# A change to a kernel

A Trainium2 kernel in raw Bass. Each change is traced through the code before it is run; then its result is given, and at the end why.

## The inputs

From the reference program:

~~~python
D_MODEL = 1024
BATCH = 1
SEQ = 256
DEPTH = 1
DEC_BATCH = 8
DEC_SEQ = 4
PAST_LEN = 256
PAGE_SIZE = 128
HEAD_DIM = 64
GROUP_WIDTH = D_MODEL // 2
GROUP_HEADS = GROUP_WIDTH // HEAD_DIM
N_KV_HEADS = 2 * GROUP_HEADS
MOBA_BLOCK = 256
MOBA_TOP_K = 3
Q_BLOCK = 128
ROPE_THETA = 10000.0
N_MEM = 256
MEM_HEADS = 4
MEM_HEAD_DIM = D_MODEL // MEM_HEADS
MEM_WIDTH = MEM_HEADS * MEM_HEAD_DIM
N_EXPERTS = 32
TOP_K = 4
D_FF = D_MODEL
SWIGLU_LIMIT = 7.0
SWIGLU_ALPHA = 1.702
EXPERT_BLOCK = 128
DEEPNORM_ALPHA = (2 * DEPTH) ** 0.25
DEEPNORM_BETA = (8 * DEPTH) ** -0.25
LN_EPS = 1e-5
RMS_EPS = 1e-6
ATT_SCALE = HEAD_DIM ** -0.5
F32 = jnp.float32
kernel_name = 'moba_stickbreak_hybrid_decode_step'
_drawn_inputs = setup_inputs
def setup_inputs(seed: int = 0) -> dict:
    key = jax.random.key(seed)
    ks = jax.random.split(key, 32)
    def nrm(i, shape, scale):
        return jax.random.normal(ks[i], shape, F32) * scale
    n_pages = PAST_LEN // PAGE_SIZE
    n_used = DEC_BATCH * n_pages
    n_phys = n_used + max(1, n_used // 4)
    page_table = jax.random.permutation(ks[0], n_phys)[:n_used].reshape(DEC_BATCH, n_pages).astype(jnp.int32)
    L, D, GW, E, F = DEPTH, D_MODEL, GROUP_WIDTH, N_EXPERTS, D_FF
    return {
        'x_prompt': nrm(1, (BATCH, SEQ, D), 1.0),
        'x_sample': nrm(2, (DEC_BATCH, DEC_SEQ, D), 1.0),
        'mem_prompt': nrm(3, (BATCH, N_MEM, D), 1.0),
        'cache_k': nrm(4, (L, n_phys, PAGE_SIZE, N_KV_HEADS, HEAD_DIM), 1.0),
        'cache_v': nrm(5, (L, n_phys, PAGE_SIZE, N_KV_HEADS, HEAD_DIM), 1.0),
        'cache_mem_k': nrm(6, (L, DEC_BATCH, N_MEM, MEM_HEADS, MEM_HEAD_DIM), 1.0),
        'cache_mem_v': nrm(7, (L, DEC_BATCH, N_MEM, MEM_HEADS, MEM_HEAD_DIM), 1.0),
        'page_table': page_table,
        'w_in': nrm(8, (L, D, 6 * GW), D ** -0.5),
        'g_moba': 1.0 + nrm(9, (L, GW), 0.02),
        'g_sb': 1.0 + nrm(10, (L, GW), 0.02),
        'w_out': nrm(11, (L, 2 * GW, D), (2 * GW) ** -0.5 * DEEPNORM_BETA),
        'ln1_g': 1.0 + nrm(12, (L, D), 0.02),
        'ln1_b': nrm(13, (L, D), 0.02),
        'w_mq': nrm(14, (L, D, MEM_WIDTH), D ** -0.5),
        'w_mkv': nrm(15, (L, D, 2 * MEM_WIDTH), D ** -0.5),
        'w_mo': nrm(16, (L, MEM_WIDTH, D), MEM_WIDTH ** -0.5 * DEEPNORM_BETA),
        'ln2_g': 1.0 + nrm(17, (L, D), 0.02),
        'ln2_b': nrm(18, (L, D), 0.02),
        'w_router': nrm(19, (L, D, E), D ** -0.5),
        'b_router': nrm(20, (L, E), 0.01),
        'w_gu': nrm(21, (L, E, D, 2 * F), D ** -0.5),
        'b_gu': nrm(22, (L, E, 2 * F), 0.02),
        'w_down': nrm(23, (L, E, F, D), F ** -0.5 * DEEPNORM_BETA),
        'b_down': nrm(24, (L, E, D), 0.02),
        'ln3_g': 1.0 + nrm(25, (L, D), 0.02),
        'ln3_b': nrm(26, (L, D), 0.02),
    }
def setup_inputs(seed=0):
    import zlib
    import numpy as np
    out = dict(_drawn_inputs(seed))
    spreads = {}
    factors = {'g_moba': 8.354,
     'g_sb': 3.744,
     'b_gu': 8.0,
     'b_down': 6.235,
     'ln3_g': 7.882,
     'ln3_b': 7.864,
     'b_router': 3.424}
    for name, (base, spread) in spreads.items():
        noise = np.random.default_rng([zlib.crc32(name.encode()), seed]).standard_normal(out[name].shape)
        drawn = base * np.exp(spread * noise) if base else spread * noise
        out[name] = __import__('jax').numpy.asarray(drawn.astype(out[name].dtype))
    for name, factor in factors.items():
        out[name] = (out[name] * factor).astype(out[name].dtype)
    return out
~~~

## The kernel

This version passes the check below. Parts that the changes do not touch are left out, as marked.

~~~python
from contextlib import ExitStack
import concourse.bass as bass
from concourse import mybir
F32 = mybir.dt.float32
BF16 = mybir.dt.bfloat16
I32 = mybir.dt.int32
U32 = mybir.dt.uint32
ALU = mybir.AluOpType
ACT = mybir.ActivationFunctionType
AX = mybir.AxisListType.X
P = 128
D = 1024
KB = D // P
# ... lines 14 to 16 left out
T = NPT + NS
# ... lines 18 to 21 left out
HD = 64
# ... lines 23 to 27 left out
ALPHA = 2.0 ** 0.25
LN_EPS, RMS_EPS = 1e-5, 1e-6
NE = 32
TOPK = 4
CAP = 32
REPS = P // CAP
MORE = 8
MAX_BLOCKS = 4 * T // CAP + NE
LIMIT, SW_ALPHA = 7.0, 1.702
# ... lines 37 to 39 left out
FIRST = 2
GROUP = 5
SLOT = 2048
LATE = 4
KEEP = 12240
EARLY = 6
WIDE = 9
# ... lines 47 to 53 stand in the diff
SUMS = (("tri", 128), ("one", 128), ("one1024", 128))
_at = 0
for _name, _n in RESIDENT + TABLES + SUMS:
    CONST[_name] = (_at, _n)
    _at += _n
TABLES_AT, SUMS_AT = CONST["cos"][0], CONST["tri"][0]
CONST_W = _at
def const_table():
    import numpy as np
    c = np.zeros((P, CONST_W), np.float32)
    def put(name, a):
        at, n = CONST[name]
        c[: a.shape[0], at:at + n] = a
# ... lines 67 to 94 left out
    put("eye4", np.tile(np.eye(32), (4, 1)))
    put("steps", CAP * np.arange(MORE + 2)[None, :].repeat(P, 0))
    rest = NE - FIRST
    odd = list(range(1, rest, 2))
# ... lines 99 to 105 stand in the diff
    items += [("w", "k", i) for i in range(4)] + [("w", "q", i) for i in range(4)] + [("w", "v", i) for i in range(3)]
    items += [("mem",), ("w", "v", 3)] + [item for i in range(3) for item in (("w", "mv", i), ("ck", i))]
# ... lines 108 to 117 left out
def build(nc, A, O):
    ctx = ExitStack()
    with ctx:
        def sb(name, shape, dt=F32):
            return ctx.enter_context(nc.sbuf_tensor(name, shape, dt))
        def sem(name):
            return ctx.enter_context(nc.semaphore(name))
        ring = sb("ring", [P, ALL * SLOT])
        keep = sb("keep", [P, KEEP])
        bank = [ctx.enter_context(nc.psum_tensor(f"bank{i}", [P, 512], F32)) for i in range(8)]
        RESIDENT_AT = 11008
        TABLES_IN, SUMS_IN = EARLY * SLOT, LAST_SLOT * SLOT + 1600
        def C(name, a=0, b=None, rows=P):
            at, n = CONST[name]
            home, at = ((keep, RESIDENT_AT + at) if at < TABLES_AT else (ring, TABLES_IN + at - TABLES_AT) if at < SUMS_AT
                        else (ring, SUMS_IN + at - SUMS_AT))
            return home[0:rows, at + a:at + (n if b is None else b)]
        def carve(base, at, *shape):
            n = 1
            for s in shape:
                n *= s
            v = base[:, at:at + n]
            if len(shape) == 2:
                v = v.rearrange("p (a b) -> p a b", a=shape[0])
            elif len(shape) == 3:
                v = v.rearrange("p (a b c) -> p a b c", a=shape[0], b=shape[1])
            return v
# ... lines 145 to 186 left out
        L0 = LAST_SLOT * SLOT
# ... lines 188 to 200 left out
        nxf = ring[:, L0 + 504:L0 + 536]
        REST = NE - FIRST
        expert_id, key_base = ring[0:NE, L0 + 536:L0 + 537], ring[0:NE, L0 + 540:L0 + 540 + REST]
        key = ring[0:NE, L0 + 572:L0 + 572 + REST]
        own_s, cmp_s = ring[0:NE, L0 + 604:L0 + 604 + REST], ring[0:NE, L0 + 636:L0 + 636 + REST]
# ... lines 206 to 219 stand in the diff
        rankm = carve(keep, 7584, 3, NE)
        gate_s = carve(keep, 7680, 256)
# ... lines 222 to 232 stand in the diff
        lgs = keep[:, 8448:8448 + T]
        bgu = keep[0:96, 9984:9984 + 1024].bitcast(BF16)
        R0 = RESIDENT_AT + TABLES_AT
        gpick = carve(keep, R0, 3, P)
        w_router = carve(keep, R0, KB, NE)
        small = keep[:, R0 + 384:R0 + 416]
        eps_small = keep[:, R0 + 416:R0 + 419]
        vec = keep[:, R0 + 420:R0 + 460]
# ... lines 241 to 249 stand in the diff
        tables_in = sem("tables_in")
        vec_in = sem("vec_in")
# ... lines 252 to 256 left out
        chunk_used = sem("chunk_used")
# ... lines 258 to 261 left out
        pool_step = sem("pool_step")
        zeroed = sem("zeroed")
        eps_ready = sem("eps_ready")
        var_ready = sem("var_ready")
        rstd_ready = sem("rstd_ready")
# ... lines 267 to 272 stand in the diff
        out_read = [sem(f"out_read{i}") for i in range(2)]
        s_stick = sem("s_stick")
        centered = sem("centered")
        rms_done = sem("rms_done")
        moe_dve = sem("moe_dve")
# ... lines 278 to 298 left out
        late_in = sem("late_in")
# ... lines 300 to 304 left out
        first_picked = sem("first_picked")
        seated = sem("seated")
        order_full = sem("order_full")
        order_read = sem("order_read")
        bias_used = sem("bias_used")
# ... lines 310 to 316 stand in the diff
        picked = sem("picked")
        token_full = sem("token_full")
        gather_read = sem("gather_read")
        gather_turned = sem("gather_turned")
# ... lines 321 to 326 stand in the diff
        act_turned = sem("act_turned")
        actT_ready = sem("actT_ready")
        sel_turned = sem("sel_turned")
        selT_ready = sem("selT_ready")
        down_done = sem("down_done")
        y_ready = sem("y_ready")
        comb = sem("comb")
        added = sem("added")
# ... lines 335 to 367 left out
        def place_sample_out(eng, copy, quad, g):
# ... lines 369 to 371 left out
            for hh in range(2):
                rows = slice(HD * hh, HD * hh + HD)
# ... lines 374 to 393 left out
        COMB_BANK = (4, 5, 6, 7)
        LAST_BANK = (COMB_BANK, (0, 1, 3, 2))
        def quarter(ap, j):
            return ap.rearrange("p (g n) -> p g n", g=2)[:, :, 256 * j:256 * j + 256]
        def eps_col(eps, rows=P):
# ... lines 399 to 440 left out
        def _(pe):
# ... lines 442 to 450 left out
            def turn_blocks(name, pieces):
                ps, full = open_fill(name)
                at = 0
                for src in pieces:
                    rows, cols = src.shape[0], src.shape[1]
# ... lines 456 to 508 left out
            def score(p):
# ... lines 510 to 514 left out
                for q0, n_keys, at in ((0, P, 0), (P, 256, P)):
                    for hh in range(2):
                        rows = slice(HD * hh, HD * hh + HD)
# ... lines 518 to 679 left out
            def part_sum(ps, src, m, n):
                rows = slice(32 * (m % 4), 32 * (m % 4) + 32)
# ... lines 682 to 695 left out
            def norm_parts(n, kind):
# ... lines 697 to 699 left out
                for m0 in (0, 4):
# ... lines 701 to 705 left out
                    if n == 1:
                        for m in range(m0, m0 + 4):
                            rows = slice(32 * (m % 4), 32 * (m % 4) + 32)
# ... lines 709 to 886 left out
            pe.sem_inc(x2_used, 1)
            pe.sem_inc(picked, 1)
            pe.sem_inc(bias_used, 1)
            pe.wait_ge(moe_ready, 1)
# ... lines 891 to 899 stand in the diff
                combine_samples(2)
                for c in range(2):
                    for j in range(REPS):
# ... lines 903 to 908 stand in the diff
                    for j in range(REPS):
                        if LAST_BANK[c][j] == 2:
                            pe.wait_ge(added, n * 5 + 2)
# ... lines 912 to 945 stand in the diff
            def chunk_arrived(turn, at, j):
                i = CHUNKS_E * at + j
                uses = GROUP * CHUNKS_E // ALL
                pe.wait_ge(slot_in[i % ALL], turn * (16 * uses) + 16 * (i // ALL + 1))
                return chunk_slot(i)
            def expert_block(turn, at):
                n = pe.snap(blocks_done)
                pe.wait_ge(bias_ready, n + 1)
                for j in range(REPS):
                    last = pe.matmul(bank[1][CAP * j:CAP * j + CAP, :], ebias[0:96, :], quarter(bgu, j), start=True, stop=False)
                last.then_inc(bias_used, 1)
                pe.wait_ge(xg_ready, n + 1)
                for k in range(KB):
# ... lines 959 to 962 left out
                    if k < KB - 1:
                        last.then_inc(chunk_used, 1)
                last.then_inc(gu_done, 1)
# ... lines 966 to 971 stand in the diff
                pe.wait_ge(act_ready, n + 1)
                for i in range(2):
                    last = pe.transpose(bank[1][:, P * i:P * i + P], act_s[:, P * i:P * i + P], C("ident"))
                last.then_inc(act_turned, 1)
                pe.wait_ge(gates_picked, n + 1)
                turn_sel().then_inc(sel_turned, 1)
                turn_gathered(n + 1)
                pe.wait_ge(added, n * 5 + 2)
                pe.wait_ge(actT_ready, n + 1)
                for i in range(4):
# ... lines 982 to 987 left out
                    if i < 3:
                        last.then_inc(chunk_used, 1)
                last.then_inc(down_done, 1)
                pe.reg_add(blocks_done, blocks_done, 1)
            def expert(turn, at, place):
# ... lines 993 to 1000 stand in the diff
                for q in range(GROUP):
                    expert(turn, FIRST + q, turn * GROUP + FIRST + q)
            n = pe.snap(blocks_done)
            pe.wait_ge(y_ready, n + 1)
            pe.wait_ge(selT_ready, n + 1)
            pe.wait_ge(added, n * 5 + 1)
            combine_last(n)
        @block.sync
        def _(sp):
            sp.dma_start(C("ident"), A["consts"][:, 0:P]).then_inc(const_in, 16)
# ... lines 1011 to 1114 left out
        def _(pool):
            done = [0]
            def step(ins):
                done[0] += 1
                ins.then_inc(pool_step, 1)
            def settle():
                pool.wait_ge(pool_step, done[0])
            rows = [("g_moba", 0, 4), ("g_sb", 4, 4), ("ln1_g", 8, 8), ("ln1_b", 16, 8), ("ln2_g", 24, 8), ("ln2_b", 32, 8)]
# ... lines 1123 to 1184 left out
            pool.tensor_copy(tri16, C("tri")).then_inc(zeroed, 1)
            pool.tensor_copy(one16, C("one")).then_inc(zeroed, 1)
            pool.tensor_copy(tri4.rearrange("p (j n) -> p j n", j=REPS),
                             C("tri", 0, NS, NS).unsqueeze(1).broadcast_to([NS, REPS, NS])).then_inc(zeroed, 1)
# ... lines 1189 to 1191 left out
                step(pool.tensor_copy(ebias_src[32 * i:32 * i + 32, :], C("eye4", 0, 32)[32 * i:32 * i + 32, :]))
                settle()
            pool.sem_inc(moe_ready, 1)
            await_fill(pool, ("sq part", 1))
            for j in range(REPS):
                pool.dma_start(y_s[NE * j:NE * j + NE, :], A["b_down"][0][:, 256 * j:256 * j + 256]).then_inc(late_in, 16)
            pool.wait_ge(mean_ready, 2)
            mean_pair = mean_s.unsqueeze(1).broadcast_to([P, 2, T])
            for h in (2, 3):
                y = yT[:, 2 * h:2 * h + 2, :]
                pool.tensor_tensor(y, y, mean_pair, ALU.subtract).then_inc(centered, 1)
            pool.wait_ge(route_ready, 2)
            blocks_done = pool.alloc_register("pool_blocks")
            pool.reg_mov(blocks_done, 0)
# ... lines 1206 to 1241 stand in the diff
            expert_block(pool.value_load(order[0:1, NE - 1:NE], min_val=0, max_val=NE - 1), 0)
            pool.wait_ge(ln3_in, 16 * (2 + 2 * REPS))
            pool.wait_ge(fin_norm, 1)
            pool.tensor_tensor(acc[:, 0, 0:512], acc[:, 0, 0:512], ln3[:, 0, 0:512], ALU.mult).then_inc(fin_pool, 1)
            pool.wait_ge(fin_pool, 1)
            pool.tensor_tensor(acc[:, 0, 0:512], acc[:, 0, 0:512], ln3[:, 1, 0:512], ALU.add).then_inc(fin_pool, 1)
# ... lines 1248 to 1251 left out
        def _(act):
            done, exps, sticks = [0], [0], [0]
            def step(ins):
                done[0] += 1
                ins.then_inc(act_step, 1)
            def settle():
                act.wait_ge(act_step, done[0])
            def copy(out, in_, scale=1.0):
                return act.activation(out, in_, ACT.Copy, scale=scale)
# ... lines 1261 to 1432 left out
            def layer_norm(n, kind, out, gamma, beta, mid, between):
# ... lines 1434 to 1445 left out
                for m in range(KB):
                    act.wait_ge(norm_mul, 4 * n + m // 2 + 1)
                    act.activation(out[:, m, :], yT[:, m, :], ACT.Identity, bias=vec[:, beta + m:beta + m + 1],
                                   scale=vec[:, gamma + m:gamma + m + 1]).then_inc(norm_done, 1)
# ... lines 1450 to 1504 left out
            def token_tile(n, whole, samples, scale):
# ... lines 1506 to 1508 left out
                if c < 2:
                    return copy(whole[:, c, 512 * h:512 * h + 512], ps[:, :], scale)
                return copy(samples, ps[:, 0:256], scale)
            for n in range(len(TOKEN_TILES)):
# ... lines 1513 to 1526 stand in the diff
                last = token_tile(n, tok, tok2, 1.0)
            last.then_inc(y_ready, 1)
            act.wait_ge(route_ready, 2)
            def expert_block():
# ... lines 1531 to 1546 stand in the diff
                act.wait_ge(fin_var, i)
                act.activation(small[:, 24 + c:25 + c], small[:, 24 + c:25 + c], ACT.Sqrt).then_inc(fin_root, 1)
            final_root(1, 0)
            act.wait_ge(fin_scale, 1)
            for h in range(2):
                x = acc[:, 0, 512 * h:512 * h + 512]
                act.activation(x, x, ACT.Identity, bias=small[:, 28:29], scale=small[:, 24:25]).then_inc(fin_norm, 1)
# ... lines 1554 to 1556 left out
            for j in range(REPS):
                act.dma_start(O["y_sample"][:, 256 * j:256 * j + 256], acc2[NS * j:NS * j + NS, :]).then_inc(y_stored, 16)
        @block.vector
        def _(dve):
            done, fronts, exps, logs = [0], [0], [0], [0]
            def step(ins):
                done[0] += 1
                ins.then_inc(dve_step, 1)
            def settle():
                dve.wait_ge(dve_step, done[0])
# ... lines 1567 to 1637 left out
                    step(dve.tensor_tensor_scan(out[:, a:b][:, ::-1], src, C("zero").broadcast_to([P, b - a]), 0.0, ALU.add, ALU.add))
# ... lines 1639 to 1868 left out
            step(dve.tensor_scalar(key_base, C("iota", FIRST, NE, NE), -1.0, 64.0, ALU.mult, ALU.add))
# ... lines 1870 to 1872 left out
            dve.tensor_tensor(lgs, ps[:, 0:T], rstd, ALU.mult).then_inc(read_sem(("lg part",)), 1)
# ... lines 1874 to 1876 left out
                step(dve.tensor_tensor_scan(sum_row[:, 0:n], row, C("zero", rows=1).broadcast_to([1, n]), 0.0, ALU.add, ALU.add))
# ... lines 1878 to 1885 left out
            dve.tensor_scalar(small[:, 0:3], top[:, :, 0:1].rearrange("p c a -> p (c a)"), -1.0, None, ALU.mult).then_inc(router_go, 1)
# ... lines 1887 to 1891 left out
            step(dve.tensor_tensor(eq, C("iota", 0, NE).unsqueeze(1).broadcast_to([P, 3 * TOPK, NE]),
                                   topf.unsqueeze(2).broadcast_to([P, 3 * TOPK, NE]), ALU.is_equal))
# ... lines 1894 to 1903 left out
            dve.tensor_tensor(over, ps[0:NE, 96:128].unsqueeze(2).broadcast_to([NE, NE, MORE]),
                              C("steps", 1, MORE + 1, NE).unsqueeze(1).broadcast_to([NE, NE, MORE]), ALU.is_gt).then_inc(read_sem(("rank",)), 1)
            await_read(dve, ("rank",))
            settle()
            step(dve.tensor_reduce(nxf[0:NE, :], over, AX, ALU.add))
            settle()
# ... lines 1910 to 1923 stand in the diff
            settle()
            step(dve.tensor_tensor(own_s, C("ident", FIRST, NE, NE), key, ALU.mult))
            step(dve.tensor_reduce(own_count, count_s, AX, ALU.add))
# ... lines 1927 to 1933 left out
            dve.tensor_scalar(seat_s, C("seat", 0, REST, NE), place, None, ALU.is_equal).then_inc(seated, 1)
# ... lines 1935 to 1945 left out
            step(dve.scalar_tensor_tensor(gpick[:, 2, :].rearrange("p (j e) -> p j e", j=REPS),
                                          C("diag4").rearrange("p (j e) -> p j e", j=REPS), 0.0,
                                          gates[:, 2, :].unsqueeze(1).broadcast_to([P, REPS, NE]), ALU.is_ge, ALU.mult))
            settle()
            dve.sem_inc(gates_ready, 1)
            ps = bank[1]
# ... lines 1952 to 1958 stand in the diff
            running_sum(nblk_row, NE)
            settle()
            step(copy(before_at[0:1, :], sum_row))
            settle()
# ... lines 1963 to 1980 stand in the diff
                for i in range(5):
                    dve.wait_ge(comb, n * 5 + i + 1)
                    add_output(i)
            def expert_block():
                n = dve.snap(blocks_done)
                dve.wait_ge(gu_done, n + 1)
                dve.tensor_scalar(gate_s, bank[1][:, 0:256], LIMIT, None, ALU.min).then_inc(sig_in, 1)
                dve.tensor_scalar(up_s, bank[1][:, 256:512], LIMIT, -LIMIT, ALU.min, ALU.max).then_inc(moe_dve, 1)
                dve.wait_ge(moe_dve, n * 2 + 2)
                dve.wait_ge(sig_in, n + 1)
                dve.scalar_tensor_tensor(up_s, up_s, 1.0, gate_s, ALU.add, ALU.mult).then_inc(moe_dve, 1)
# ... lines 1992 to 2000 stand in the diff
                return small[:, 16 + 2 * c:18 + 2 * c]
            def final_add(c):
                for j in range(REPS):
                    dve.wait_ge(comb, n * 5 + 1 + REPS * c + j + 1)
# ... lines 2005 to 2018 left out
            def final_apply(c, i, x, gamma, beta):
# ... lines 2020 to 2023 left out
                dve.scalar_tensor_tensor(x, x, small[:, 24 + c:25 + c], beta, ALU.mult, ALU.add).then_inc(fin_ready, 1)
            dve.wait_ge(added, n * 5 + 1)
            dve.wait_ge(comb, n * 5 + 1)
            dve.tensor_tensor(acc2, acc2, bank[2][:, 256:512], ALU.add).then_inc(added, 1)
            dve.wait_ge(added, n * 5 + 2)
# ... lines 2029 to 2033 left out
            dve.scalar_tensor_tensor(square, mean, mean, square, ALU.mult, ALU.add).then_inc(fin_part, 1)
# ... lines 2035 to 2082 left out
~~~

## The check

Each version is built for the chip and then run in the instruction-level simulator with its race detector on. The run must end, and the outputs must be finite and agree with the reference within bounds. A version can fail by a data race, a semaphore race, a deadlock, NaN or inf, wrong values, a read of memory that it has not written, or a refusal by the build. The simulator fills memory that was never written with NaN and refuses most reads of bytes that still belong to an earlier tile. The race detector takes semaphore waits and drains, with what follows from them, as order. Queue order serves between TensorE's matmuls and transposes, except in the row-tile case below; on another engine it does not order a compute instruction's write after an earlier compute instruction's read, whatever the distance. It also counts as data races, when nothing orders them, two engines on one PSUM bank and 32-partition quadrant, reads included; two matmuls from different row tiles of one tiling mode into one bank and quadrant; and two Pool instructions in which different Q7 cores both read or both write the same 16 partitions, the cores being counted from each operand's start partition. A wait on an engine's compute instruction covers its earlier compute instructions. Most reads of SBUF or PSUM bytes last written under another tensor's name are refused, padding included.

## Change 1, to the kernel above

~~~diff
--- before.py
+++ after.py
@@ -47,7 +47,7 @@
 LAST_SLOT = ALL - 1
 ROT = 4
 CONST = {}
-RESIDENT = (("ident", 128), ("slot4", 128), ("diag4", 128), ("iota", 32), ("eye4", 32), ("steps", MORE + 2), ("zero", 1),
+RESIDENT = (("ident", 128), ("slot4", 128), ("diag4", 128), ("iota", 64), ("eye4", 32), ("steps", MORE + 2), ("zero", 1),
             ("seat", 30))
 TABLES = (("cos", T), ("sin", T), ("causal", 3 * 128), ("strict", 128), ("strict_add", 128), ("new_causal", 64),
           ("new_strict", 64), ("new_strict_add", 64), ("one512", 128))
@@ -99,7 +99,7 @@
     middle = rest // 4 - 1
     places = odd[middle:-1] + odd[:middle] + list(range(rest - 2, -1, -2)) + [odd[-1]]
     put("seat", np.argsort(places)[None, :].repeat(P, 0))
-    put("iota", np.arange(32)[None, :].repeat(P, 0))
+    put("iota", np.arange(64)[None, :].repeat(P, 0))
     return c
 def plan_items():
     items = [("xp",), ("xs",)]
@@ -206,14 +206,19 @@
         seat_s, count_s = ring[0:NE, L0 + 668:L0 + 668 + REST], ring[0:NE, L0 + 700:L0 + 700 + NE]
         own_key, place, own_count = (ring[0:NE, L0 + 732 + i:L0 + 733 + i] for i in range(3))
         nblk_row, sum_row = ring[0:1, L0 + 736:L0 + 768], ring[0:1, L0 + 768:L0 + 800]
-        total_f = ring[0:1, L0 + 800:L0 + 801]
+        total_f = ring[0:1, L0 + 800:L0 + 802]
+        passes_f = ring[0:1, L0 + 804:L0 + 804 + FIRST]
         acc = carve(keep, 0, 2, D)
         acc2 = keep[:, 2048:2304]
         tok = carve(keep, 2304, 2, D)
         tok2 = keep[:, 4352:4608]
         selT = carve(keep, 4608, 3 * P)
-        pick = carve(keep, 4992, 3, CAP)
-        group_mean = keep[:, 5120:5120 + P]
+        pick = carve(keep, 4992, 3, 2 * CAP)
+        group_mean = keep[:, 5184:5184 + P]
+        selT2 = carve(keep, 5312, 3 * P)
+        gate2, sig2, up2, act2 = (carve(keep, 5696 + 256 * i, 256) for i in range(4))
+        y2_s = carve(keep, 6720, 256)
+        xg_both = carve(keep, 6976, 512)
         order = keep[:, 7488:7520].bitcast(I32)
         nblk_at = keep[:, 7520:7552].bitcast(I32)
         before_at = keep[:, 7552:7584].bitcast(I32)
@@ -222,11 +227,11 @@
         sig_s = carve(keep, 7936, 256)
         up_s = carve(keep, 8192, 256)
         act_s = carve(keep, 8448, 256)
-        actT = carve(keep, 8704, 2, P)
-        xg_s = carve(keep, 8960, 256)
-        xgT = carve(keep, 9216, KB, CAP)
-        y_s = carve(keep, 9472, 256)
-        first_pick = carve(keep, 9728, 3, CAP)
+        actT = carve(keep, 8704, 4, P)
+        xg_s = xg_both[:, 0:256]
+        xgT = carve(keep, 9216, 2 * KB, CAP)
+        y_s = carve(keep, 9728, 256)
+        first_pick = carve(keep, 8768, 3, 2 * CAP)
         eq = carve(keep, 7680, 3 * TOPK, NE)
         eqg = carve(keep, 8064, 3 * TOPK, NE)
         over = carve(keep, 8064, NE, MORE)[0:NE]
@@ -241,9 +246,10 @@
         gates = carve(keep, R0 + 460, 3, NE)
         rcol = keep[:, R0 + 556:R0 + 559]
         gcol = keep[:, R0 + 560:R0 + 563]
+        rcol2 = keep[:, R0 + 598:R0 + 601]
         ebias = keep[:, R0 + 564:R0 + 580].bitcast(BF16)
         ebias_src = keep[:, R0 + 580:R0 + 596].bitcast(BF16)
-        total_blocks = keep[0:1, R0 + 596:R0 + 597].bitcast(I32)
+        rest_blocks, first_passes = (keep[0:1, R0 + 596 + i:R0 + 597 + i].bitcast(I32) for i in range(2))
         ln3, ln3_s = carve(ring, 4 * SLOT, 2, D), carve(ring, 5 * SLOT, 2, 256)
         const_in = sem("const_in")
         pages_in = sem("pages_in")
@@ -267,6 +273,7 @@
         router_in = sem("router_in")
         mean_ready = sem("mean_ready")
         token_acc = sem("token_acc")
+        rank_taken = sem("rank_taken")
         roped = sem("roped")
         stick_ready = sem("stick_ready")
         scores_read = [sem(f"scores_read{i}") for i in range(2)]
@@ -310,7 +317,6 @@
         route_ready = sem("route_ready")
         gates_ready = sem("gates_ready")
         bias_ready = sem("bias_ready")
-        rank_taken = sem("rank_taken")
         x2_used = sem("x2_used")
         moe_ready = sem("moe_ready")
         sel_ready = sem("sel_ready")
@@ -321,6 +327,17 @@
         gates_picked = sem("gates_picked")
         xg_ready = sem("xg_ready")
         gu_done = sem("gu_done")
+        pair_sig_in = sem("pair_sig_in")
+        pair_sig = sem("pair_sig")
+        pair_dve = sem("pair_dve")
+        pair_act = sem("pair_act")
+        pair_turned = sem("pair_turned")
+        pair_selT = sem("pair_selT")
+        pair_gates = sem("pair_gates")
+        pair_y = sem("pair_y")
+        pair_comb = sem("pair_comb")
+        pair_added = sem("pair_added")
+        pair_step = sem("pair_step")
         sig_in = sem("sig_in")
         sig_ready = sem("sig_ready")
         act_ready = sem("act_ready")
@@ -891,9 +908,9 @@
             pe.wait_ge(route_ready, 2)
             blocks_done = pe.alloc_register("pe_blocks")
             pe.reg_mov(blocks_done, 0)
-            def combine_part(c, j, at, col):
+            def combine_part(c, j, at, col, sel=selT, y=y_s):
                 rows = slice(CAP * j, CAP * j + CAP)
-                return pe.matmul(bank[at][:, col:col + 256], selT[rows, P * c:P * c + P], y_s[rows, :], start=True, stop=True)
+                return pe.matmul(bank[at][:, col:col + 256], sel[rows, P * c:P * c + P], y[rows, :], start=True, stop=True)
             def combine_samples(at):
                 pe.matmul(bank[at][:, 256:512], selT[:, 2 * P:3 * P], y_s, start=True, stop=True).then_inc(comb, 1)
             def combine():
@@ -903,6 +920,13 @@
                         last = combine_part(c, j, COMB_BANK[j], 256 * c)
                         if c:
                             last.then_inc(comb, 1)
+            def combine_other():
+                pe.matmul(bank[0][:, 0:256], selT2[:, 2 * P:3 * P], y2_s, start=True, stop=True).then_inc(pair_comb, 1)
+                for c in range(2):
+                    for j in range(REPS):
+                        last = combine_part(c, j, COMB_BANK[j], 256 * c, selT2, y2_s)
+                        if c:
+                            last.then_inc(pair_comb, 1)
             def combine_last(n):
                 combine_samples(2)
                 for c in range(2):
@@ -912,34 +936,49 @@
                         combine_part(c, j, LAST_BANK[c][j], 0).then_inc(comb, 1)
                 pe.wait_ge(fin_part, 1)
                 pe.matmul(bank[3][:, 256:258], group_mean, small[:, 20:22], start=True, stop=True).then_inc(fin_sum, 1)
-            def gather_rows(whole, samples, chosen):
+            def gather_rows(whole, samples, chosen, b):
+                at, own = 256 * b, slice(CAP * b, CAP * b + CAP)
                 for c in range(2):
                     for j in range(REPS):
-                        pe.matmul(bank[0][CAP * j:CAP * j + CAP, 0:256], chosen[:, c, :], whole[:, c, 256 * j:256 * j + 256],
-                                  start=(c == 0), stop=False)
+                        pe.matmul(bank[0][CAP * j:CAP * j + CAP, at:at + 256], chosen[:, c, own],
+                                  whole[:, c, 256 * j:256 * j + 256], start=(c == 0), stop=False)
                 for j in range(REPS):
                     rows = slice(NS * j, NS * j + NS)
-                    last = pe.matmul(bank[0][CAP * j:CAP * j + CAP, 0:256], chosen[rows, 2, :], samples[rows, :],
+                    last = pe.matmul(bank[0][CAP * j:CAP * j + CAP, at:at + 256], chosen[rows, 2, own], samples[rows, :],
                                      start=False, stop=True)
-                last.then_inc(picked, 1)
+                return last
             def gather(n):
                 pe.wait_ge(sel_ready, n + 1)
-                gather_rows(tok, tok2, pick)
+                gather_rows(tok, tok2, pick, 0).then_inc(picked, 1)
+            def gather_pair(n):
+                pe.wait_ge(sel_ready, n + 1)
+                gather_rows(tok, tok2, pick, 0)
+                gather_rows(tok, tok2, pick, 1).then_inc(picked, 1)
             def turn_gathered(n):
                 pe.wait_ge(gather_read, n + 1)
                 for i in range(2):
                     last = pe.transpose(bank[0][:, 256 + P * i:256 + P * i + P], xg_s[:, P * i:P * i + P], C("ident"))
                 last.then_inc(gather_turned, 1)
-            def turn_sel():
+            def turn_gathered_pair(n):
+                pe.wait_ge(gather_read, n + 1)
+                for i in range(4):
+                    last = pe.transpose(bank[0][:, P * i:P * i + P], xg_both[:, P * i:P * i + P], C("ident"))
+                last.then_inc(gather_turned, 1)
+            def turn_sel(at=3):
                 for c in range(3):
-                    last = pe.transpose(bank[3][:, P * c:P * c + P], gpick[:, c, :], C("ident"))
+                    last = pe.transpose(bank[at][:, P * c:P * c + P], gpick[:, c, :], C("ident"))
                 return last
+            def turn_sel_beside():
+                for c in range(2):
+                    pe.transpose(bank[3][:, 256 + P * c:256 + P * c + P], gpick[:, c, :], C("ident"))
+                return pe.transpose(bank[2][:, 256:256 + P], gpick[:, 2, :], C("ident"))
             def gather_first():
                 pe.wait_ge(first_picked, 1)
                 pe.wait_ge(token_acc, len(TOKEN_TILES))
-                gather_rows(acc, acc2, first_pick)
+                gather_rows(acc, acc2, first_pick, 0)
+                gather_rows(acc, acc2, first_pick, 1).then_inc(picked, 1)
             gather_first()
-            turn_gathered(0)
+            turn_gathered_pair(0)
             pe.wait_ge(gates_ready, 1)
             turn_sel().then_inc(sel_turned, 1)
             pe.wait_ge(order_read, 1)
@@ -966,6 +1005,7 @@
                 pe.wait_ge(y_ready, n + 1)
                 pe.wait_ge(selT_ready, n + 1)
                 pe.wait_ge(added, n * 5 + 1)
+                pe.wait_ge(pair_added, pairs_added)
                 pe.wait_ge(late_in, 16 * LATE)
                 combine()
                 gather(n + 1)
@@ -993,8 +1033,71 @@
                 n_blocks = pe.value_load(nblk_at[0:1, bass.ds(place, 1)], min_val=1, max_val=MORE + 1)
                 with pe.Fori(0, n_blocks):
                     expert_block(turn, at)
+            GU_BANK = (1, 3)
+            def expert_pair(at):
+                n = pe.snap(blocks_done)
+                pe.wait_ge(bias_ready, n + 1)
+                pe.wait_ge(selT_ready, n + 1)
+                for b in range(2):
+                    for j in range(REPS):
+                        last = pe.matmul(bank[GU_BANK[b]][CAP * j:CAP * j + CAP, :], ebias[0:96, :], quarter(bgu, j),
+                                         start=True, stop=False)
+                last.then_inc(bias_used, 1)
+                pe.wait_ge(xg_ready, n + 1)
+                for k in range(KB):
+                    w = chunk_arrived(0, at, k)
+                    for b in range(2):
+                        for j in range(REPS):
+                            last = pe.matmul(bank[GU_BANK[b]][CAP * j:CAP * j + CAP, :], xgT[:, KB * b + 4 * (k % 2) + k // 2, :],
+                                             quarter(w, j), start=False, stop=(k == KB - 1))
+                    if k < KB - 1:
+                        last.then_inc(chunk_used, 1)
+                    if k == 3:
+                        pe.wait_ge(gates_picked, n + 1)
+                        pe.wait_ge(y_ready, n + 1)
+                        turn_sel(2).then_inc(pair_turned, 1)
+                last.then_inc(gu_done, 1)
+                pe.wait_ge(pair_selT, n + 1)
+                pe.wait_ge(added, n * 5 + 1)
+                pe.wait_ge(pair_added, n * 5 + 1)
+                pe.wait_ge(late_in, 16 * LATE)
+                combine()
+                gather_pair(n + 1)
+                pe.wait_ge(act_ready, n + 1)
+                for i in range(2):
+                    pe.transpose(bank[1][:, P * i:P * i + P], act_s[:, P * i:P * i + P], C("ident"))
+                pe.wait_ge(pair_act, n + 1)
+                for i in range(2):
+                    last = pe.transpose(bank[1][:, 256 + P * i:256 + P * i + P], act2[:, P * i:P * i + P], C("ident"))
+                last.then_inc(act_turned, 1)
+                turn_gathered_pair(n + 1)
+                pe.wait_ge(added, n * 5 + 2)
+                pe.wait_ge(actT_ready, n + 1)
+                for i in range(4):
+                    w = chunk_arrived(0, at, KB + i).rearrange("p (r n) -> p r n", r=2)
+                    for r in range(2):
+                        f = 2 * i + r
+                        for b in range(2):
+                            for j in range(REPS):
+                                last = pe.matmul(bank[2 + b][CAP * j:CAP * j + CAP, 0:256],
+                                                 actT[:, 2 * b + r, CAP * i:CAP * i + CAP], w[:, r, 256 * j:256 * j + 256],
+                                                 start=(f == 0), stop=(f == KB - 1))
+                    if i < 3:
+                        last.then_inc(chunk_used, 1)
+                last.then_inc(down_done, 1)
+                pe.wait_ge(pair_gates, n + 1)
+                turn_sel_beside().then_inc(sel_turned, 1)
+                pe.wait_ge(pair_y, n + 1)
+                pe.wait_ge(xg_ready, n + 2)
+                pe.wait_ge(added, n * 5 + 6)
+                combine_other()
+                pe.reg_add(blocks_done, blocks_done, 1)
             for at in range(FIRST):
-                expert(0, at, at)
+                n_passes = pe.value_load(nblk_at[0:1, at:at + 1], min_val=1, max_val=MORE // 2 + 1)
+                with pe.Fori(0, n_passes):
+                    expert_pair(at)
+            n = pe.snap(blocks_done)
+            pairs_added = pe.snap(n * 5 + 1)
             pe.wait_ge(order_ready, 1)
             with nc.Fori(0, (NE - FIRST) // GROUP, engines=bass.OrderedEngineSet([pe.engine]), hint_back_edge=True,
                          head_slot={pe.engine: 0}) as turn:
@@ -1206,36 +1309,73 @@
             base = done[0]
             def expert_block(e, block):
                 n = pool.snap(blocks_done)
+                m = pool.snap(singles_done)
                 pool.wait_ge(picked, n + 1)
-                pool.wait_ge(pool_step, n * 9 + base)
+                pool.wait_ge(pool_step, m * 9 + base)
                 pool.tensor_tensor(rcol, rankm[:, :, bass.ds(e, 1)].rearrange("p c a -> p (c a)"),
                                    C("steps")[:, bass.ds(block, 1)].broadcast_to([P, 3]), ALU.subtract).then_inc(pool_step, 1)
-                pool.wait_ge(pool_step, n * 9 + base + 1)
+                pool.wait_ge(pool_step, m * 9 + base + 1)
                 pool.sem_inc(rank_taken, 1)
                 for c in range(3):
-                    pool.tensor_scalar(pick[:, c, :], C("slot4", 0, CAP), rcol[:, c:c + 1], None, ALU.is_equal).then_inc(pool_step, 1)
-                pool.wait_ge(pool_step, n * 9 + base + 4)
+                    pool.tensor_scalar(pick[:, c, 0:CAP], C("slot4", 0, CAP), rcol[:, c:c + 1], None, ALU.is_equal).then_inc(pool_step, 1)
+                pool.wait_ge(pool_step, m * 9 + base + 4)
                 pool.sem_inc(sel_ready, 1)
                 pool.wait_ge(bias_used, n + 1)
                 pool.tensor_copy(ebias[0:96, :], ebias_src[0:96, bass.ds(e, 1)].broadcast_to([96, CAP])).then_inc(pool_step, 1)
-                pool.wait_ge(pool_step, n * 9 + base + 5)
+                pool.wait_ge(pool_step, m * 9 + base + 5)
                 pool.sem_inc(bias_ready, 1)
                 pool.wait_ge(sel_turned, n + 1)
                 pool.tensor_copy(gcol, gates[:, :, bass.ds(e, 1)].rearrange("p c a -> p (c a)")).then_inc(pool_step, 1)
-                pool.wait_ge(pool_step, n * 9 + base + 6)
+                pool.wait_ge(pool_step, m * 9 + base + 6)
                 pool.sem_inc(rank_taken, 1)
                 for c in range(3):
                     pool.tensor_scalar(gpick[:, c, :], C("diag4" if c == 2 else "slot4"), rcol[:, c:c + 1], gcol[:, c:c + 1],
                                        ALU.is_equal, ALU.mult).then_inc(pool_step, 1)
-                pool.wait_ge(pool_step, n * 9 + base + 9)
+                pool.wait_ge(pool_step, m * 9 + base + 9)
                 pool.sem_inc(gates_picked, 1)
                 pool.reg_add(blocks_done, blocks_done, 1)
+                pool.reg_add(singles_done, singles_done, 1)
             def expert(e, at):
                 n_blocks = pool.value_load(nblk_at[0:1, bass.ds(at, 1)], min_val=1, max_val=MORE + 1)
                 with pool.Fori(0, n_blocks) as i:
                     expert_block(e, i)
+            def expert_pair(e, first):
+                n = pool.snap(blocks_done)
+                taken = n * 13
+                ranks = rankm[:, :, bass.ds(e, 1)].rearrange("p c a -> p (c a)")
+                pool.wait_ge(picked, n + 1)
+                for b, r in ((0, rcol), (1, rcol2)):
+                    pool.tensor_tensor(r, ranks, C("steps")[:, bass.ds(first + b, 1)].broadcast_to([P, 3]),
+                                       ALU.subtract).then_inc(pair_step, 1)
+                pool.wait_ge(pair_step, taken + 2)
+                pool.sem_inc(rank_taken, 1)
+                for c in range(3):
+                    pool.tensor_scalar(pick[:, c, :], C("iota"), rcol[:, c:c + 1], None, ALU.is_equal).then_inc(pair_step, 1)
+                pool.wait_ge(pair_step, taken + 5)
+                pool.sem_inc(sel_ready, 1)
+                pool.wait_ge(bias_used, n + 1)
+                pool.tensor_copy(ebias[0:96, :], ebias_src[0:96, bass.ds(e, 1)].broadcast_to([96, CAP])).then_inc(pair_step, 1)
+                pool.wait_ge(pair_step, taken + 6)
+                pool.sem_inc(bias_ready, 1)
+                pool.wait_ge(sel_turned, n + 1)
+                pool.tensor_copy(gcol, gates[:, :, bass.ds(e, 1)].rearrange("p c a -> p (c a)")).then_inc(pair_step, 1)
+                pool.wait_ge(pair_step, taken + 7)
+                for b, (r, ready) in enumerate(((rcol, gates_picked), (rcol2, pair_gates))):
+                    if b:
+                        pool.wait_ge(pair_turned, n + 1)
+                    pool.sem_inc(rank_taken, 1)
+                    for c in range(3):
+                        pool.tensor_scalar(gpick[:, c, :], C("diag4" if c == 2 else "slot4"), r[:, c:c + 1], gcol[:, c:c + 1],
+                                           ALU.is_equal, ALU.mult).then_inc(pair_step, 1)
+                    pool.wait_ge(pair_step, taken + 10 + 3 * b)
+                    pool.sem_inc(ready, 1)
+                pool.reg_add(blocks_done, blocks_done, 1)
             with pool.Fori(0, FIRST) as e:
-                expert(e, e)
+                n_passes = pool.value_load(nblk_at[0:1, bass.ds(e, 1)], min_val=1, max_val=MORE // 2 + 1)
+                with pool.Fori(0, n_passes) as i:
+                    expert_pair(e, i * 2)
+            singles_done = pool.alloc_register("pool_singles")
+            pool.reg_mov(singles_done, 0)
             pool.wait_ge(order_ready, 1)
             with pool.Fori(FIRST, NE) as at:
                 expert(pool.value_load(order[0:1, bass.ds(at, 1)], min_val=0, max_val=NE - 1), at)
@@ -1513,14 +1653,17 @@
                 token_tile(n, acc, acc2, ALPHA).then_inc(token_acc, 1)
             blocks_done = act.alloc_register("act_blocks")
             act.reg_mov(blocks_done, 0)
-            def gathered(n, scale=1.0):
+            def gathered(n, width, scale=1.0):
                 act.wait_ge(picked, n + 2)
-                copy(xg_s, bank[0][:, 0:256], scale).then_inc(gather_read, 1)
+                copy(xg_both[:, 0:width], bank[0][:, 0:width], scale).then_inc(gather_read, 1)
             def turned(n):
                 act.wait_ge(gather_turned, n + 1)
-                copy(xgT, bank[0][:, 256:512].rearrange("p (a b) -> p a b", b=CAP)).then_inc(xg_ready, 1)
-            gathered(0, 1.0 / ALPHA)
-            turned(0)
+                copy(xgT[:, 0:KB, :], bank[0][:, 256:512].rearrange("p (a b) -> p a b", b=CAP)).then_inc(xg_ready, 1)
+            def turned_pair(n):
+                act.wait_ge(gather_turned, n + 1)
+                copy(xgT, bank[0][:, :].rearrange("p (a b) -> p a b", b=CAP)).then_inc(xg_ready, 1)
+            gathered(0, 512, 1.0 / ALPHA)
+            turned_pair(0)
             act.wait_ge(sel_turned, 1)
             copy(selT, bank[3][:, 0:3 * P]).then_inc(selT_ready, 1)
             for n in range(len(TOKEN_TILES)):
@@ -1531,16 +1674,37 @@
                 n = act.snap(blocks_done)
                 act.wait_ge(sig_in, n + 1)
                 act.activation(sig_s, gate_s, ACT.Sigmoid, scale=SW_ALPHA).then_inc(sig_ready, 1)
-                gathered(n + 1)
+                gathered(n + 1, 256)
                 act.wait_ge(act_turned, n + 1)
-                copy(actT, bank[1][:, 0:256].rearrange("p (a b) -> p a b", b=P)).then_inc(actT_ready, 1)
+                copy(actT[:, 0:2, :], bank[1][:, 0:256].rearrange("p (a b) -> p a b", b=P)).then_inc(actT_ready, 1)
                 turned(n + 1)
                 act.wait_ge(sel_turned, n + 2)
                 copy(selT, bank[3][:, 0:3 * P]).then_inc(selT_ready, 1)
                 act.wait_ge(down_done, n + 1)
                 copy(y_s, bank[2][:, 0:256]).then_inc(y_ready, 1)
                 act.reg_add(blocks_done, blocks_done, 1)
-            with act.Fori(0, act.value_load(total_blocks, min_val=NE, max_val=MAX_BLOCKS)):
+            def expert_pair():
+                n = act.snap(blocks_done)
+                act.wait_ge(pair_turned, n + 1)
+                copy(selT2, bank[2][:, 0:3 * P]).then_inc(pair_selT, 1)
+                act.wait_ge(sig_in, n + 1)
+                act.activation(sig_s, gate_s, ACT.Sigmoid, scale=SW_ALPHA).then_inc(sig_ready, 1)
+                act.wait_ge(pair_sig_in, n + 1)
+                act.activation(sig2, gate2, ACT.Sigmoid, scale=SW_ALPHA).then_inc(pair_sig, 1)
+                gathered(n + 1, 512)
+                act.wait_ge(act_turned, n + 1)
+                copy(actT, bank[1][:, :].rearrange("p (a b) -> p a b", b=P)).then_inc(actT_ready, 1)
+                turned_pair(n + 1)
+                act.wait_ge(down_done, n + 1)
+                copy(y2_s, bank[2][:, 0:256]).then_inc(pair_y, 1)
+                copy(y_s, bank[3][:, 0:256]).then_inc(y_ready, 1)
+                act.wait_ge(sel_turned, n + 2)
+                copy(selT[:, 0:256], bank[3][:, 256:512])
+                copy(selT[:, 256:384], bank[2][:, 256:384]).then_inc(selT_ready, 1)
+                act.reg_add(blocks_done, blocks_done, 1)
+            with act.Fori(0, act.value_load(first_passes, min_val=FIRST, max_val=MAX_BLOCKS)):
+                expert_pair()
+            with act.Fori(0, act.value_load(rest_blocks, min_val=NE - FIRST, max_val=MAX_BLOCKS)):
                 expert_block()
             act.preload_act_table_set("sqrt_and_others")
             def final_root(i, c):
@@ -1910,14 +2074,20 @@
             step(dve.tensor_scalar(rankm, rankm, -1.0, None, ALU.add))
             step(dve.tensor_scalar(nxf[0:NE, :], nxf[0:NE, :], 1.0, None, ALU.add))
             settle()
-            step(copy(nblk_at[0:1, 0:FIRST], nxf[0:1, 0:FIRST]))
-            step(dve.tensor_reduce(total_f, nxf[0:1, :], AX, ALU.add))
-            settle()
-            step(copy(total_blocks, total_f))
+            step(dve.tensor_reduce(passes_f, over[0:1, 0:FIRST, 1:MORE:2], AX, ALU.add))
+            step(dve.tensor_reduce(total_f[:, 0:1], nxf[0:1, FIRST:NE], AX, ALU.add))
+            settle()
+            step(dve.tensor_scalar(passes_f, passes_f, 1.0, None, ALU.add))
+            step(copy(rest_blocks, total_f[:, 0:1]))
+            settle()
+            step(copy(nblk_at[0:1, 0:FIRST], passes_f))
+            step(dve.tensor_reduce(total_f[:, 1:2], passes_f, AX, ALU.add))
+            settle()
+            step(copy(first_passes, total_f[:, 1:2]))
             settle()
             dve.sem_inc(route_ready, 1)
-            dve.tensor_tensor(first_pick, C("slot4", 0, CAP).unsqueeze(1).broadcast_to([P, 3, CAP]),
-                              rankm[:, :, 0:1].broadcast_to([P, 3, CAP]), ALU.is_equal).then_inc(first_picked, 1)
+            dve.tensor_tensor(first_pick, C("iota").unsqueeze(1).broadcast_to([P, 3, 2 * CAP]),
+                              rankm[:, :, 0:1].broadcast_to([P, 3, 2 * CAP]), ALU.is_equal).then_inc(first_picked, 1)
             counts = nxf[0:NE, FIRST:NE]
             step(dve.scalar_tensor_tensor(key, counts, 64.0, key_base, ALU.mult, ALU.add))
             step(dve.tensor_tensor(count_s, C("ident", 0, NE, NE), nxf[0:NE, :], ALU.mult))
@@ -1952,7 +2122,7 @@
             dve.wait_ge(order_full, 1)
             step(copy(order[0:1, FIRST:NE], ps[0:1, 0:REST]))
             step(copy(nblk_at[0:1, FIRST:NE], ps[0:1, NE:NE + REST]))
-            step(copy(nblk_row[:, 0:FIRST], nxf[0:1, 0:FIRST]))
+            step(copy(nblk_row[:, 0:FIRST], passes_f))
             dve.tensor_copy(nblk_row[:, FIRST:NE], ps[0:1, NE:NE + REST]).then_inc(order_read, 1)
             dve.wait_ge(order_read, 1)
             settle()
@@ -1963,18 +2133,20 @@
             dve.sem_inc(order_ready, 1)
             dve.wait_ge(token_acc, len(TOKEN_TILES))
             dve.sem_inc(added, 1)
+            dve.sem_inc(pair_added, 1)
             dve.wait_ge(x2_used, 1)
             dve.tensor_scalar(group_mean.rearrange("p (j n) -> p j n", j=REPS), C("eye4").unsqueeze(1).broadcast_to([P, REPS, NS]),
                               1.0 / REPS, None, ALU.mult).then_inc(moe_dve, 1)
             dve.wait_ge(moe_dve, 1)
             blocks_done = dve.alloc_register("dve_blocks")
             dve.reg_mov(blocks_done, 0)
+            def added_to(i):
+                return acc[:, 0:2, 256 * (i - 1):256 * i], bank[COMB_BANK[i - 1]][:, :].rearrange("p (c n) -> p c n", c=2)
             def add_output(i):
                 if i == 0:
                     a, ps = acc2, bank[2][:, 256:512]
                 else:
-                    a = acc[:, 0:2, 256 * (i - 1):256 * i]
-                    ps = bank[COMB_BANK[i - 1]][:, :].rearrange("p (c n) -> p c n", c=2)
+                    a, ps = added_to(i)
                 dve.tensor_tensor(a, a, ps, ALU.add).then_inc(added, 1)
             def add_outputs(n):
                 dve.wait_ge(added, n * 5 + 1)
@@ -1992,9 +2164,43 @@
                 dve.wait_ge(moe_dve, n * 2 + 3)
                 dve.wait_ge(sig_ready, n + 1)
                 dve.tensor_tensor(act_s, up_s, sig_s, ALU.mult).then_inc(act_ready, 1)
+                dve.wait_ge(pair_added, pairs_added)
                 add_outputs(n)
                 dve.reg_add(blocks_done, blocks_done, 1)
-            with dve.Fori(0, dve.value_load(total_blocks, min_val=NE, max_val=MAX_BLOCKS)):
+            def expert_pair():
+                n = dve.snap(blocks_done)
+                dve.wait_ge(gu_done, n + 1)
+                dve.tensor_scalar(gate_s, bank[1][:, 0:256], LIMIT, None, ALU.min).then_inc(sig_in, 1)
+                dve.tensor_scalar(gate2, bank[3][:, 0:256], LIMIT, None, ALU.min).then_inc(pair_sig_in, 1)
+                dve.tensor_scalar(up_s, bank[1][:, 256:512], LIMIT, -LIMIT, ALU.min, ALU.max).then_inc(moe_dve, 1)
+                dve.tensor_scalar(up2, bank[3][:, 256:512], LIMIT, -LIMIT, ALU.min, ALU.max).then_inc(pair_dve, 1)
+                dve.wait_ge(moe_dve, n * 2 + 2)
+                dve.wait_ge(sig_in, n + 1)
+                dve.scalar_tensor_tensor(up_s, up_s, 1.0, gate_s, ALU.add, ALU.mult).then_inc(moe_dve, 1)
+                dve.wait_ge(pair_dve, n * 2 + 1)
+                dve.wait_ge(pair_sig_in, n + 1)
+                dve.scalar_tensor_tensor(up2, up2, 1.0, gate2, ALU.add, ALU.mult).then_inc(pair_dve, 1)
+                dve.wait_ge(moe_dve, n * 2 + 3)
+                dve.wait_ge(sig_ready, n + 1)
+                dve.tensor_tensor(act_s, up_s, sig_s, ALU.mult).then_inc(act_ready, 1)
+                dve.wait_ge(pair_dve, n * 2 + 2)
+                dve.wait_ge(pair_sig, n + 1)
+                dve.tensor_tensor(act2, up2, sig2, ALU.mult).then_inc(pair_act, 1)
+                add_outputs(n)
+                dve.wait_ge(added, n * 5 + 6)
+                for i in range(5):
+                    dve.wait_ge(pair_comb, n * 5 + i + 1)
+                    if i == 0:
+                        a, ps = acc2, bank[0][:, 0:256]
+                    else:
+                        a, ps = added_to(i)
+                    dve.tensor_tensor(a, a, ps, ALU.add).then_inc(pair_added, 1)
+                dve.reg_add(blocks_done, blocks_done, 1)
+            with dve.Fori(0, dve.value_load(first_passes, min_val=FIRST, max_val=MAX_BLOCKS)):
+                expert_pair()
+            n = dve.snap(blocks_done)
+            pairs_added = dve.snap(n * 5 + 1)
+            with dve.Fori(0, dve.value_load(rest_blocks, min_val=NE - FIRST, max_val=MAX_BLOCKS)):
                 expert_block()
             n = dve.snap(blocks_done)
             def moments(c):
~~~

### Trace

1. The diff, in order.
 - `iota` grows to 64 columns.
 - Scratch in `ring`: `total_f` becomes two columns, `passes_f` is new.
 - `keep`: `pick` and `first_pick` get 64 slots; `selT2`, `gate2`, `sig2`, `up2`, `act2`, `y2_s`, `xg_both` are new; `actT`, `xgT` double; `y_s` and `first_pick` move.
 - `rcol2` is added; `rest_blocks` and `first_passes` replace `total_blocks`.
 - Eleven `pair_*` semaphores; `rank_taken` is allocated elsewhere.
 - PE: `combine_other`, two-block gather and turn, `turn_sel(at)`, `turn_sel_beside` (banks 3 and 2), `expert_pair` for the first two experts.
 - Pool: `expert_pair`, with `singles_done` for the rest.
 - ACT: wider copies and `expert_pair`.
 - DVE: pass counts, wider `first_pick`, `expert_pair`.

2. Space in `keep`: `pick` 4992..5184, `group_mean` ..5312, `selT2` ..5696, four buffers ..6720, `y2_s` ..6976, `xg_both` ..7488, where `order` starts. `actT` 8704..9216, `xgT` ..9728, `y_s` ..9984, where `bgu` starts. TABLES_AT goes from 489 to 521, so R0 = 11529 and `rcol2` ends at 12130, below 12240. `first_pick` 8768..8960 lies inside `actT` but beyond `lgs` (8448..8736). `actT` is written after `act_turned`, which PE raises after `gather_first`. No overlap is live among the printed names.

3. Are the pass counts right? `over` holds count > 32(i+1). The slice `1:MORE:2` tests 64, 128, 192, 256, so plus one gives ceil(count/64), at most 5 for 288 tokens. Its last `first + b` is 9, and `steps` has 10 columns. `over` is not overwritten in the printed lines before that reduce. Closed.

4. Gather indices. Feature block k = 2j+ii of block b lands at column group 8b+4ii+j of bank 0; PE reads `xgT[:, KB * b + 4 * (k % 2) + k // 2, :]`, which agrees. In `gather_rows` the second half's `start=True` clears bits over the whole bank and quadrant, but the first half has finished its sum by then, and the Trainium skill's page on PSUM says only bits are cleared, not data. Closed.

5. Pool counts. One pair pass adds 2+3+1+1+3+3 = 13 to `pair_step`, matching `n * 13`. Pass 0 needs `picked` 1, `bias_used` 1 and `sel_turned` 1, all raised before the pairs. PE pass 0's `gather_pair(1)` wants `sel_ready` 2, from Pool pass 1, which needs `pair_turned` 1, raised by PE at k == 3. Pass 1's `picked` 2 comes from `gather_first`. At the last pair pass a single block supplies the `sel_ready`; columns 32..63 of `pick` are then stale but written, and the extra rows go unused. No cycle appears.

6. Does DVE order its accumulations? `add_outputs(n+1)` waits only for `added` and `comb`, while pass n's pair adds raise `pair_added`. PE raises that `comb` after `pe.wait_ge(pair_added, n * 5 + 1)` of its own pass, so the order follows through PE. Singles wait for `pairs_added` directly. `moe_dve` reaches 2n+2 and 2n+3, `pair_dve` 2n+1 and 2n+2, as waited for. `up2` is rewritten after a `gu_done` that follows PE's wait on `pair_act`. Closed.

7. Banks in a pair pass, first half. Bias matmuls into bank 3 follow `selT_ready` n+1, which ACT raises after its copies from banks 2 and 3. `turn_sel(2)` follows `y_ready` n+1. `combine()` overwrites bank 2 columns 256..511 after `pair_selT`. Bank 0 is gathered into after `pair_added` n*5+1 and `xg_ready` n+1. The down matmuls into bank 2 wait for `added` n*5+2, so DVE has read the sample part. Those into bank 3 come after DVE's reads, by `pair_act`. These hold.

8. Banks in the second half. PE runs `last.then_inc(down_done, 1)`, then `pe.wait_ge(pair_gates, n + 1)`, then `turn_sel_beside().then_inc(sel_turned, 1)`. That writes `bank[3][:, 256 + P * c:...]` for c = 0, 1 and `bank[2][:, 256:256 + P]`, on all 128 partitions. ACT, released by the same `down_done` n+1, runs `copy(y2_s, bank[2][:, 0:256])` and `copy(y_s, bank[3][:, 0:256])`. Does anything hold the transposes behind those copies? The PE waits on the copies, `pair_y` n+1 and, next pass, `y_ready`, stand after `turn_sel_beside`.

9. Could `pair_gates` carry that order indirectly? In pass 0 Pool raises it after `sel_turned` 1, `gates_picked` and `pair_turned` 1, the last from k == 3 of the gate/up loop. None depends on ACT's copies after `down_done`. Pool can finish its second `gpick` during the down matmuls, so PE goes straight from the last down matmul into bank 3 while ACT reads bank 2 and then bank 3. The columns are disjoint (0..255 read, 256..511 written), but the Trainium skill's page on PSUM states that two engines on one bank and quadrant collide whichever columns they touch, and asks for guarding by bank and quadrant. The check counts this too. Even if Pool were late, no wait would order the two sides.

10. The other end: ACT's `selT` copies wait for `sel_turned` n+2, so they follow the transposes. `combine_other` uses bank 0 after `xg_ready` n+2 and banks 4..7 after `added` n*5+6. Only the transposes beside the down results are open.

11. Weighing: the arithmetic, counters and layout traced hold, and no hang shows. The unordered pair, PE's `turn_sel_beside` against ACT's reads of banks 2 and 3, exists in every pair pass from pass 0, so the race detector is expected to report a PSUM bank conflict before any value is compared.

Verdict before the run: it fails with a data race (chance of passing: 5 in 100).

### Result

The version failed with a data race.

~~~text
PsumBankConflict: PSUM bank conflict (core 0): Activation READ(bank2) and the earlier PE WRITE(bank2) both use PSUM bank 2, partitions 0-31, and nothing orders them: the earlier instruction is PE instruction #1608 and engine Activation is only synchronized with PE instructions through #1605.
Prior Instruction I-2276 :  PE Matmult out=[dt.float32@bank2_set+256:[[512, 128], [1, 128]]] in=[dt.float32@keep_set+11008:[[12240, 128], [1, 128]], dt.float32@keep_set+11785:[[12240, 128], [1, 128]]] start_tensor_calc=True stop_tensor_calc=True is_transpose=True tile_size=(128, 128) tile_position=(0, 0)  update:S[sel_turned]++1
Current Instruction I-5753 : ACT Activation wait:S[down_done]>=R[Activation_tmp_5734] out=[dt.float32@keep_set+6720:[[12240, 128], [1, 256]]] in=[dt.float32@bank2_set:[[512, 128], [1, 256]], 0, 1, 0] func=ActivationFunctionType.Copy  update:S[pair_y]++1
~~~

## Trying a fix

Steps 8 and 9 found this. PE #1608, writing bank 2 at +256, is the last transpose of `turn_sel_beside`; ACT I-5753 is `copy(y2_s, bank[2][:, 0:256])`, released by `down_done` and so ordered only after #1605. Bank 3's `y_s` copy is exposed likewise; one `y_ready` wait before both transposes cures both.

~~~diff
--- before.py
+++ after.py
@@ -1087,6 +1087,7 @@
                 last.then_inc(down_done, 1)
                 pe.wait_ge(pair_gates, n + 1)
+                pe.wait_ge(pair_y, n + 1)
+                pe.wait_ge(y_ready, n + 2)
                 turn_sel_beside().then_inc(sel_turned, 1)
-                pe.wait_ge(pair_y, n + 1)
                 pe.wait_ge(xg_ready, n + 2)
                 pe.wait_ge(added, n * 5 + 6)
~~~

`y_ready` is 1 before the passes and n + 2 once pass n has copied banks 2 and 3, so both reads precede the transposes. ACT raises it before it waits for `sel_turned` n + 2 and needs only `down_done`, so no cycle forms. Counts and space do not change. The remaining risk is a second fault, such as reuse of `keep` in left-out lines, that the first conflict hid; the printed bank and buffer reuse traces cleanly. Chance of passing: 80 in 100.

The patched version passed the check.

The run confirms that the waits for ACT's copies close the fault in the simulator; the patched version was not run on a chip. The patch cures it, giving up the overlap of these transposes with the copies. `pair_y` is redundant beside `y_ready`, and bank 3's share was not tested alone. Against "before both transposes", `for c in range(2)` plus `return pe.transpose` make three. Against "needs only `down_done`", ACT first passes `act.wait_ge(act_turned, n + 1)` and other waits, still without a cycle.

## Why change 1 failed

The deciding rule is in the check and on the Trainium skill's PSUM page: two engines in one bank and quadrant conflict even on disjoint columns.

The earlier passing kernel turned into bank 3 before its down matmuls, and ACT read its down result from bank 2, so the two never shared a bank there.

A chip would be harmed whenever the accesses overlap: the page measures an error and wrong reads. That is not run here.

The trace in hindsight. Steps 8 and 9 decided it: they name `turn_sel_beside` against ACT's copies from banks 2 and 3, and rule out `pair_gates` as an order. The message confirms the bank 2 pair; no run shows the same gap on bank 3 by itself.

One side statement is false. Step 3 says "plus one gives ceil(count/64)"; at count 0 the code gives 1, not 0. The two agree from 1 to 288, and the forecast does not rest on it.

Step 3's claim that `over` survives is limited to printed lines.

The patched version keeps the pass counts, the 13 `pair_step` increments and the buffer layout, so its pass supports steps 2, 4, 5 and 6 within the simulator, and step 3 for the counts that the run met.

To carry over. When PE writes into free columns of a PSUM bank that still holds a result, check that some wait orders those writes against the other engine's access to that bank and quadrant, one way or the other. A semaphore raised by a third engine gives that order only if its own chain starts behind the first of the two accesses.
